# A change to a kernel

A Trainium2 kernel in raw Bass. Each change is traced through the code before it is run; then its result is given, and at the end why.

## The inputs

From the reference program:

~~~python
D_MODEL = 1024
BATCH = 1
SEQ = 128
DEPTH = 2
DEC_BATCH = 1
DEC_SEQ = 512
PAST_LEN = 128
GRID_W = 64
EPS = 1e-6
ML_HEADS = 4
ML_DIM = 64
ML_WIDTH = ML_HEADS * ML_DIM
ML_CHUNK = 128
CM_GROUPS = 4
CM_DIM = 64
CM_WIDTH = CM_GROUPS * CM_DIM
CM_CHUNK = 128
MLA_HEADS = 8
MLA_NOPE = 64
MLA_ROPE = 32
MLA_V = 64
MLA_Q_RANK = 256
MLA_KV_RANK = 256
MLA_WIDTH = MLA_HEADS * MLA_V
MLA_QBLOCK = 128
ROPE_AXIS = MLA_ROPE // 2
ROPE_THETA = 10000.0
MIX_WIDTH = ML_WIDTH + CM_WIDTH + MLA_WIDTH
IN_SPLITS = (ML_WIDTH, ML_WIDTH, ML_WIDTH, ML_WIDTH, ML_HEADS, ML_HEADS, ML_HEADS, ML_HEADS, CM_WIDTH, CM_WIDTH, MLA_Q_RANK, MLA_KV_RANK, MLA_ROPE)
IN_COLS = 4 * ML_WIDTH + 4 * ML_HEADS + 2 * CM_WIDTH + MLA_Q_RANK + MLA_KV_RANK + MLA_ROPE
PEER_HEADS = 8
PEER_NKEYS = 128
PEER_EXPERTS = PEER_NKEYS * PEER_NKEYS
PEER_DKEY = 256
PEER_TOPK = 16
PEER_TOKBLOCK = 128
kernel_name = 'hybrid_mlstm_sgu_mla_peer_diffusion_step'
~~~

The reference program's inputs, by name, type and shape:

~~~text
x_prompt: float32 [1, 128, 1024]
x_sample: float32 [1, 512, 1024]
c: float32 [1, 1024]
cache_mla_ckv: float32 [1, 2, 128, 256]
cache_mla_krope: float32 [1, 2, 128, 32]
state_mlstm_C: float32 [1, 2, 2, 4, 64, 64]
state_mlstm_n: float32 [1, 2, 2, 4, 64]
state_mlstm_m: float32 [1, 2, 2, 4]
c_ctx: float32 [1024]
norm1_g: float32 [2, 1024]
ada_w: float32 [2, 1024, 6144]
ada_b: float32 [2, 6144]
w_in: float32 [2, 1024, 2096]
mlstm_gate_b: float32 [2, 16]
cm_norm_g: float32 [2, 256]
cm_ws: float32 [2, 4, 128, 128]
cm_b: float32 [2, 4, 128]
mla_q_norm_g: float32 [2, 256]
mla_w_uq: float32 [2, 256, 768]
mla_kv_norm_g: float32 [2, 256]
mla_w_ukv: float32 [2, 256, 1024]
w_out: float32 [2, 1024, 1024]
norm2_g: float32 [2, 1024]
peer_w_q: float32 [2, 1024, 2048]
peer_subkeys: float32 [2, 2, 128, 128]
peer_u: float32 [2, 16384, 1024]
peer_v: float32 [2, 16384, 1024]
final_g: float32 [1024]
~~~

## The kernel

This version passes the check below. Parts that the changes do not touch are left out, as marked.

~~~python
import math
from contextlib import ExitStack
import numpy as np
import concourse.bass as bass
from concourse import mybir
F32 = mybir.dt.float32
F32R = mybir.dt.float32r
BF16 = mybir.dt.bfloat16
U32 = mybir.dt.uint32
ALU = mybir.AluOpType
ACT = mybir.ActivationFunctionType
AX = mybir.AxisListType
P = 128
D = 1024
KD = D // P
DEPTH = 2
DEPTH_RUN = DEPTH
NT = 5
T = NT * P
NS = 4
EPS = 1e-6
H = 4
HD = 64
AH = 8
ROPE = 32
QK = HD + ROPE
KT = NT + 1
SCALE = float(QK) ** -0.5
# ... lines 29 to 31 left out
NKEYS = 128
MASKED = -1e30
ROWS = 36
GB = 64
NB = T // GB
HOTS = 4
NG = 4
GROUPS = NKEYS // NG
# ... lines 40 to 42 left out
R_A, R_WK, R_WIN, R_EM = range(4)
def col(ap, n):
    return ap.unsqueeze(len(ap.shape)).to_broadcast(list(ap.shape) + [n])
# ... lines 46 to 49 left out
    def sem(self, name):
        s = self.nc.alloc_semaphore(name)
        self.sems.append(s)
        return s
# ... lines 54 to 60 left out
def build_program(nc, a, o, upto=99):
    K = Kernel(nc, a, o)
    ctx = ExitStack()
    dbg = o.get("dbg")
    def sb(name, shape, dt=F32, stack=ctx):
        return stack.enter_context(nc.sbuf_tensor(name, shape, dt))
# ... lines 67 to 76 left out
    ps = ctx.enter_context(nc.psum_tensor("ps", [P, 8, 512], F32))
    g_dram = nc.dram_tensor("g_dram", [2, 2, D], F32, kind="Internal").ap()
    gates_dram = nc.dram_tensor("gates_dram", [NB, P, NKEYS * GB], F32, kind="Internal").ap()
    def normalise(act, dve, pe, which, start):
        psum_ready, hT_taken_act, hT_taken_dve = start["tp"], start["ta"], start["td"]
        sh, sc = 2 * which, 2 * which + 1
        hT, xn = start["hT"], start["x_n"]
        if act is not None:
            for t in range(NT):
                act.activation(xn[:, 1, :], x[:, t, :], ACT.Square,
                               accum_out=ss[:, t:t + 1]).then_inc(start["sq"], 1)
                act.wait_ge(start["sq"], t + 1)
            act.activation(rstd[:, 0:NT], ss[:, 0:NT], ACT.Sqrt, bias=eps_col[:, 0:1], scale=1.0 / D).then_inc(start["rt"], 1)
            if "mod" in start:
                act.wait_ge(start["mod"], 4)
            for t in range(NT):
                c = 0 if t == 0 else 1
                act.wait_ge(psum_ready, t + 1)
                for k in range(4):
                    ins = act.activation(hT[:, k, t * P:(t + 1) * P], ps[:, 4 + 2 * (t % 2), k * P:(k + 1) * P],
                                         ACT.Identity, bias=modT[:, sh, k, c:c + 1], scale=modT[:, sc, k, c:c + 1])
                ins.then_inc(hT_taken_act, 1)
        if dve is not None:
# ... lines 100 to 108 left out
            for t in range(NT):
# ... lines 110 to 113 left out
                for k in range(4):
                    ins = dve.tensor_scalar(hT[:, 4 + k, t * P:(t + 1) * P],
# ... lines 116 to 134 left out
    def modulation_sems(prefix, new):
        return dict(slot=[new(f"{prefix}_slot{i}") for i in range(3)], bias=new(f"{prefix}_bias"),
                    psum=new(f"{prefix}_psum"), copied=new(f"{prefix}_copied"), spread=new(f"{prefix}_spread"),
                    taken=new(f"{prefix}_taken"), stored=[new(f"{prefix}_stored{i}") for i in range(2)])
    def modulation_loads(sp, m, ring, rows, ada, bias, slot_free):
        sp.dma_start(mod_bias[:, :, :], bias).then_inc(m["bias"], 16)
# ... lines 141 to 151 left out
        for half in range(2):
            sp.wait_ge(m["stored"][half], 32)
# ... lines 154 to 174 left out
    def modulation_copies(act, m, rows, after=None):
# ... lines 176 to 182 left out
        act.wait_ge(m["bias"], 16)
        copy(0)
        for j in range(CHUNKS):
            if j + 1 < CHUNKS:
                copy(j + 1)
            if not is_gate(j):
                n, kind, half = turned_before(j), j // 2, j % 2
                which = kind if kind < 2 else kind - 1
                act.wait_ge(m["spread"], n + 1)
                for i in range(4):
                    k = half * 4 + i
                    ins = act.activation(modT[:, which, k, :], ps[:, 6 + n % 2, 2 * i:2 * i + 2], ACT.Identity,
                                         bias=mod_bias[:, which, k:k + 1], scale=1.0)
# ... lines 196 to 229 left out
    hT = sb("hT", [P, KD, T], stack=s1)
# ... lines 231 to 234 left out
    ckvT = sb("ckvT", [P, 2, KT * P], stack=s1)
    krT = sb("krT", [QK, KT * P], stack=s1)
    cos_sin = sb("cos_sin", [QK, 2, NS * P], stack=s1)
# ... lines 238 to 248 left out
    v1 = sb("v1", [P, NT, H, HD + 1], stack=s4)
    bwd = xn[:, :, :].rearrange("p a b -> p (a b)")[:, 0:NT * 256].rearrange("p (t e) -> p t e", t=NT)
    rowq = sb("rowq", [ROWS, 4, T], stack=s4)
    r_i, r_e, r_f = rowq[:, R_A, :], rowq[:, R_WK, :], rowq[:, R_WIN, :]
    r_b = sb("r_b", [ROWS, T], stack=s4)
    r_u = sb("r_u", [ROWS, T], stack=s4)
    r_prev = sb("r_prev", [ROWS, NT], stack=s4)
    r_end = sb("r_end", [ROWS, NT], stack=s4)
    r_dec = sb("r_dec", [ROWS, NT], stack=s4)
    r_m = sb("r_m", [ROWS, 1], stack=s4)
    gate_b = sb("gate_b", [ROWS, 2], stack=s4)
    m0 = sb("m0", [ROWS, 1], stack=s4)
    sel8 = sb("sel8", [ROWS, 8, P], stack=s4)
    maskb = sb("maskb", [P, 2, P], stack=s4)
    cols = sb("cols", [P, 4 * NT, ROWS], stack=s4)
    dec = sb("dec", [P, 8, NT], stack=s4)
    cn = sb("cn", [P, 2, 6, 2, HD + 1], stack=s4)
    wT = sb("wT", [P, 2, 512], stack=s4)
    swT = sb("swT", [P, 2, 512], stack=s4)
    kw = sb("kw", [P, 2, 256], stack=s4)
    nd = sb("nd", [P, H, HD + 1], stack=s4)
    dd = sb("dd", [P, 2, H], stack=s4)
    wsT = sb("wsT", [P, H, P], stack=s4)
    cmb = sb("cmb", [P, H], stack=s4)
    normg = sb("normg", [P, 3, 256], stack=s4)
    s4.close()
# ... lines 275 to 281 stand in the diff
    wuq = sb("wuq", [P, 2, AH * QK], stack=s5)
    wqs = sb("wqs", [P, 2, AH * ROPE], stack=s5)
    wuk = sb("wuk", [P, 2, 512], stack=s5)
    wuv = sb("wuv", [P, 2, 512], stack=s5)
    rot = sb("rot", [QK, 2, 512], stack=s5)
    amax = sb("amax", [P, 4, 4], stack=s5)
    wout = sb("wout", [P, KD, 512], stack=s5)
    s5.close()
    s1.close()
    first_mod = modulation_sems("first_mod", K.nc.alloc_semaphore)
    ring = [wring[:, i, :, :] for i in range(3)]
    with nc.Block() as block:
        @block.sync
        def _(sp):
            modulation_loads(sp, first_mod, ring, xn[0:2, :, 0:512], a["ada_w"][DEPTH - 1], a["ada_bT"][DEPTH - 1],
                             lambda j: None)
        @block.tensor
        def _(pe):
            modulation_products(pe, first_mod, ring, xn[0:2, :, 0:512])
        @block.scalar
        def _(act):
            modulation_copies(act, first_mod, xn[0:2, :, 0:512])
    w_slot = [K.sem(f"w_slot{i}") for i in range(3)]
    a_load = K.sem("a_load")
    g_load = K.sem("g_load")
    mod_final = K.sem("mod_final")
    n1 = dict(tp=K.sem("n1_psum"), ta=K.sem("n1_act"), td=K.sem("n1_dve"), sq=K.sem("n1_sq"), rt=K.sem("n1_root"),
              xn=K.sem("n1_xn"), mod=mod_final, hT=hT, x_n=xn)
# ... lines 310 to 312 left out
    def project(l):
        with nc.Block() as block:
# ... lines 315 to 327 left out
            def _(pe):
# ... lines 329 to 335 left out
                for c in range(4):
                    pe.wait_ge(w_slot[c % 3], 16 * (c // 3 + 1))
                    for t in range(NT):
                        bank_free()
                        wide = 512 if c < 3 else 256
                        for k in range(KD):
                            ins = pe.matmul(ps[:, n % 4, 0:wide], hT[:, k, t * P:(t + 1) * P],
# ... lines 343 to 345 left out
                for b in range(2):
                    for lo, wide in ((0, 512), (512, 128)):
                        bank_free()
                        for k in range(KD):
                            ins = pe.matmul(ps[:, n % 4, 0:wide], wring[:, 3 % 3, k, 256 + b * P:256 + (b + 1) * P],
                                            hT[:, k, lo:lo + wide], start=(k == 0), stop=(k == KD - 1))
# ... lines 352 to 354 left out
                for t in range(NT):
                    bank_free()
                    for k in range(KD):
                        ins = pe.matmul(ps[:, n % 4, 0:SMALL], hT[:, k, t * P:(t + 1) * P], wsmall[:, k, :],
# ... lines 359 to 362 left out
            def _(act):
# ... lines 364 to 373 left out
                for b in range(2):
                    for lo, wide in ((0, 512), (512, 128)):
                        act.wait_ge(proj_psum, n + 1)
                        act.activation(mqT[:, b, lo:lo + wide], ps[:, n % 4, 0:wide], ACT.Copy).then_inc(proj_taken, 1)
# ... lines 378 to 384 left out
            def _(dve):
# ... lines 386 to 394 left out
                for g, gate in enumerate((gate1, gate2)):
                    dve.tensor_tensor(gate[:, :, :], gate[:, :, :], mixed[:, g, :].unsqueeze(1).to_broadcast([P, 2, D]), ALU.add)
# ... lines 397 to 428 left out
    def mixers(l):
        with nc.Block() as block:
            @block.sync
            def _(sp):
                loads = [(gate_b[:, :], a["gate_b"][l]), (m0[:, :], a["m0"][l]), (sel8[:, :, :], a["sel8"]),
                         (maskb[:, :, :], a["maskb"]), (wsT[:, :, :], a["wsT"][l]), (cmb[:, :], a["cmb"][l]),
                         (normg[:, :, :], a["normg"][l].partition_broadcast(P)), (cn[:, :, 1, :, :], a["cn0"][l]),
                         (ckvT[:, :, P:2 * P], a["cacheT"][l]), (krT[HD:QK, P:2 * P], a["kr_cacheT"][l]),
                         (cos_sin[HD:QK, :, :], a["cos_sin"])]
# ... lines 438 to 448 left out
            def _(pe):
                pe.wait_ge(b_load, 16 * 11)
                for t in range(NT):
# ... lines 452 to 459 left out
                    pe.transpose(ps[0:QK, b + 1, 2 * P:3 * P], small[:, t, 8:8 + QK], ident[:, :])
                    pe.transpose(ps[0:QK, b + 1, 3 * P:4 * P], small[:, t, 8 + ROPE:8 + ROPE + QK],
# ... lines 462 to 469 left out
                for t in range(NT):
                    if t >= 2:
                        pe.wait_ge(sgu_taken, t - 1)
                    for g in range(H):
# ... lines 474 to 493 left out
                def weights_and_scores(n):
# ... lines 495 to 498 left out
                    for m in range(H):
# ... lines 500 to 502 left out
                        ins = pe.matmul(at_m, sel8[:, d * H + h, :], r_u[:, span], start=False, stop=True)
# ... lines 504 to 506 left out
                    for m in range(H):
# ... lines 508 to 513 left out
                for n in range(2 * NT):
# ... lines 515 to 523 left out
                    for m in range(H):
# ... lines 525 to 529 left out
                    for m in range(H):
# ... lines 531 to 535 left out
                    if s < NT - 1:
# ... lines 537 to 539 left out
                        for m in range(H):
# ... lines 541 to 546 left out
            def _(act):
                act.activation(proj[:, :, MO, :], proj[:, :, MO, :], ACT.Sigmoid).then_inc(sig_done, 1)
                for t in range(NT):
                    ins = act.activation(v1[:, t, :, 0:HD], proj[:, t, MV, :].rearrange("p (h e) -> p h e", h=H), ACT.Copy)
                ins.then_inc(v1_ready, 1)
                for t in range(NT):
                    for i, c in enumerate((CV, CQ, CKV)):
                        act.activation(nd[:, :, 0:HD], proj[:, t, c, :].rearrange("p (h e) -> p h e", h=H), ACT.Square,
                                       accum_out=ss[:, 3 * t + i:3 * t + i + 1]).then_inc(sq15, 1)
                        act.wait_ge(sq15, 3 * t + i + 1)
                act.activation(rstd[:, 0:15], ss[:, 0:15], ACT.Sqrt, bias=eps_col[:, 0:1], scale=1.0 / 256).then_inc(root15, 1)
# ... lines 558 to 564 left out
                act.activation(r_e[:, :], r_e[:, :], ACT.Ln, bias=1.0).then_inc(log_ready, 1)
# ... lines 566 to 577 left out
                for n in range(2 * NT):
# ... lines 579 to 583 left out
                    for m in range(H):
                        h = (m % 2) * 2 + m // 2
                        ins = act.activation(wT[:, d, m * P:(m + 1) * P], ps[:, d, m * P:(m + 1) * P], ACT.Exp,
                                             bias=cols[:, R_A * NT + t, 32 * d + h:32 * d + h + 1])
                    ins.then_inc(w_exp, 1)
            @block.vector
            def _(dve):
# ... lines 591 to 599 left out
                for t in range(NT):
# ... lines 601 to 605 left out
                    if t == 0:
                        link(dve.tensor_copy(krT[HD:QK, 0:P], ps[HD:QK, b, 2 * P:3 * P]))
                    else:
                        pos = slice((t - 1) * P, t * P)
                        key = slice((t + 1) * P, (t + 2) * P)
                        link(dve.tensor_tensor(krT[HD:QK, key], ps[HD:QK, b, 2 * P:3 * P], cos_sin[HD:QK, 0, pos], ALU.mult))
                        link(dve.tensor_tensor(xn[HD:QK, 1, 0:P], ps[HD:QK, b, 3 * P:4 * P], cos_sin[HD:QK, 1, pos], ALU.mult))
                        link(dve.tensor_tensor(krT[HD:QK, key], krT[HD:QK, key], xn[HD:QK, 1, 0:P], ALU.add))
# ... lines 614 to 624 left out
                fwd, bwd_rows = slice(0, H), slice(32, 32 + H)
                for lo, hi in ((0, P), (P, T)):
                    dve.tensor_tensor_scan(r_b[fwd, lo:hi], one_col[fwd, :].to_broadcast([H, hi - lo]), r_f[fwd, lo:hi], 0.0, ALU.mult, ALU.add)
                    rv = slice(hi - 1, lo - 1 if lo else None, -1)
                    link(dve.tensor_tensor_scan(r_b[bwd_rows, rv], one_col[bwd_rows, :].to_broadcast([H, hi - lo]), r_f[bwd_rows, rv], 0.0,
                                                ALU.mult, ALU.add))
                link(dve.tensor_tensor(rowq[:, R_A, :], r_i[:, :], r_b[:, :], ALU.subtract))
                for lo, hi in ((0, P), (P, T)):
                    rv = slice(hi - 1, lo - 1 if lo else None, -1)
                    dve.tensor_tensor_scan(r_u[fwd, lo:hi], rowq[fwd, R_A, lo:hi], rowq[fwd, R_A, lo:hi],
                                           m0[fwd, 0:1] if lo else 0.0, ALU.max, ALU.max)
                    link(dve.tensor_tensor_scan(r_u[bwd_rows, rv], rowq[bwd_rows, R_A, rv], rowq[bwd_rows, R_A, rv],
                                                m0[bwd_rows, 0:1] if lo else 0.0, ALU.max, ALU.max))
                dve.tensor_copy(r_prev[fwd, 1:2], m0[fwd, :])
                dve.tensor_copy(r_prev[fwd, 2:NT], r_u[fwd, 2 * P - 1:T - P:P])
                dve.tensor_copy(r_end[fwd, :], r_u[fwd, P - 1:T:P])
                dve.tensor_copy(r_prev[bwd_rows, NT - 1:NT], m0[bwd_rows, :])
                dve.tensor_copy(r_prev[bwd_rows, 1:NT - 1], r_u[bwd_rows, 2 * P:T:P])
                dve.tensor_copy(r_end[bwd_rows, :], r_u[bwd_rows, 0:T:P])
                dve.tensor_tensor(r_m[fwd, :], r_b[fwd, P - 1:P], r_u[fwd, P - 1:P], ALU.add)
                link(dve.tensor_tensor(r_m[bwd_rows, :], r_b[bwd_rows, 0:1], r_u[bwd_rows, 0:1], ALU.add))
                def tiles(ap):
                    return ap.rearrange("p (t s) -> p t s", t=NT)
                dve.tensor_tensor(tiles(rowq[:, R_WK, :]), tiles(rowq[:, R_A, :]), col(r_end[:, :], P), ALU.subtract)
                dve.tensor_tensor(tiles(rowq[:, R_WIN, :]), col(r_prev[:, :], P), tiles(r_u[:, :]), ALU.subtract)
                dve.scalar_tensor_tensor(rowq[:, R_EM, :], r_b[:, :], -1.0, r_u[:, :], ALU.mult, ALU.subtract)
                link(dve.tensor_tensor(r_dec[:, :], r_prev[:, :], r_end[:, :], ALU.subtract))
                link(dve.tensor_scalar(r_u[:, :], r_u[:, :], -1.0, None, ALU.mult))
                dve.sem_inc(rows_in, 1)
                for t in range(NT):
                    dve.wait_ge(sgu_psum, t + 1)
                    for g in range(H):
                        span = slice(g * HD, (g + 1) * HD)
                        ins = dve.scalar_tensor_tensor(mixed[:, t, 256 + g * HD:256 + (g + 1) * HD], ps[:, 6 + t % 2, span],
                                                       cmb[:, g:g + 1], proj[:, t, CU, span], ALU.add, ALU.mult)
                    ins.then_inc(sgu_taken, 1)
                dve.wait_ge(cols_psum, 1)
                link(dve.tensor_copy(cols[:, 0:2 * NT, :], ps[:, 0, 0:2 * NT * ROWS].rearrange("p (a b) -> p a b", b=ROWS)))
                link(dve.tensor_copy(cols[:, 2 * NT:, :], ps[:, 1, 0:2 * NT * ROWS].rearrange("p (a b) -> p a b", b=ROWS)))
                link(dve.tensor_copy(dec[:, :, :], ps[:, 2, 0:8 * NT].rearrange("p (a b) -> p a b", b=NT)))
                dve.sem_inc(cols_taken, 1)
                for n in range(2 * NT):
                    s, d = n // 2, n % 2
                    t = s if d == 0 else (NT - s) % NT
                    dve.wait_ge(w_exp, n + 1)
                    dve.wait_ge(st_psum, n + 1)
                    if n >= 2:
                        dve.wait_ge(nd_psum, n - 1)
                    pair = lambda ap: ap.rearrange("p (a b) -> p a b", a=2)
                    dve.scalar_tensor_tensor(pair(swT[:, d, :]), ps[:, 2:4, 0:2 * P], HD ** -0.5, pair(wT[:, d, :]),
                                             ALU.mult, ALU.mult).then_inc(sw_ready, 1)
                    heads = lambda ap: ap.rearrange("p (h e) -> p h e", h=H)
                    if s < NT - 1:
                        if n >= 2:
                            dve.wait_ge(c_psum, n - 1)
                        dve.scalar_tensor_tensor(heads(kw[:, d, :]), heads(proj[:, t, MK, :]), HD ** -0.5,
                                                 col(cols[:, R_WK * NT + t, 32 * d:32 * d + H], HD), ALU.mult,
                                                 ALU.mult).then_inc(kw_ready, 1)
                    dve.wait_ge(nd_psum, n + 1)
                    win = cols[:, R_WIN * NT + t, 32 * d:32 * d + H].rearrange("p (b a) -> p a b", a=2)
                    link(dve.tensor_tensor(nd[:, :, :].rearrange("p (b a) e -> p a b e", a=2),
                                           ps[:, 5:7, 0:2 * (HD + 1)].rearrange("p a (b e) -> p a b e", b=2),
                                           col(win, HD + 1), ALU.mult))
                    link(dve.tensor_tensor(nd[:, :, :], ps[:, 4, 0:H * (HD + 1)].rearrange("p (h e) -> p h e", h=H),
                                           nd[:, :, :], ALU.add))
                    dve.sem_inc(nd_taken, 1)
                    link(dve.scalar_tensor_tensor(dd[:, 0, :], nd[:, :, HD], -1.0, nd[:, :, HD], ALU.mult, ALU.max))
                    link(dve.tensor_tensor(dd[:, 1, :], dd[:, 0, :], cols[:, R_EM * NT + t, 32 * d:32 * d + H], ALU.max))
                    link(dve.reciprocal(dd[:, 0, :], dd[:, 1, :]))
                    out = mixed[:, t, 0:256] if d == 0 else bwd[:, t, :]
                    link(dve.tensor_tensor(heads(out), nd[:, :, 0:HD], col(dd[:, 0, :], HD), ALU.mult))
                    if s < NT - 1:
                        dve.wait_ge(c_psum, n + 1)
                        to = 5 if s == 0 else s + 1
                        for m in range(H):
                            hp, hh = m // 2, m % 2
                            h = hh * 2 + hp
                            part = slice(hp * HD, (hp + 1) * HD)
                            ins = dve.scalar_tensor_tensor(cn[part, d, to, hh, :], cn[part, d, s, hh, :],
                                                           dec[part, d * H + h, t:t + 1],
                                                           ps[part, 7, hh * (HD + 1):(hh + 1) * (HD + 1)], ALU.mult, ALU.add)
                        ins.then_inc(c_ready, 1)
                link(dve.tensor_tensor(mixed[:, :, 0:256], mixed[:, :, 0:256], bwd[:, :, :], ALU.add))
                dve.wait_ge(sig_done, 1)
                link(dve.tensor_tensor(mixed[:, :, 0:256], mixed[:, :, 0:256], proj[:, :, MO, :], ALU.mult))
        if upto >= 3:
            attention(l)
    c_load = K.sem("c_load")
    wout_slot = K.sem("wout_slot")
    q_psum = K.sem("q_psum")
    q_act = K.sem("q_act")
    q_dve = K.sem("q_dve")
    k_psum = K.sem("k_psum")
    k_act = K.sem("k_act")
    kr_ready = K.sem("kr_ready")
    v_psum = K.sem("v_psum")
    v_dve = K.sem("v_dve")
    s_psum = K.sem("s_psum")
    max_ready = K.sem("max_ready")
    p_ready = K.sem("p_ready")
    pt_psum = K.sem("pt_psum")
    pt_taken = K.sem("pt_taken")
    o_psum = K.sem("o_psum")
    o_taken = K.sem("o_taken")
    mt_psum = K.sem("mt_psum")
    mt_taken = K.sem("mt_taken")
    y_psum = K.sem("y_psum")
    y_taken = K.sem("y_taken")
    c_chain = K.sem("c_chain")
    def attention(l):
        units = [(h, t) for h in range(AH) for t in range(NT)]
        def keys(t):
            return (0, P, [0]) if t == 0 else (P, KT * P, list(range(1, KT)))
        with nc.Block() as block:
            @block.sync
            def _(sp):
                sp.dma_start(wuq[:, :, :], a["wuq"][l]).then_inc(c_load, 16)
                sp.dma_start(wqs[:, :, :], a["wqs"][l]).then_inc(c_load, 16)
# ... lines 743 to 750 stand in the diff
                for h in range(AH):
                    b = 3 * (h % 2)
                    if h >= 2:
                        pe.wait_ge(q_act, h - 1)
                        pe.wait_ge(q_dve, h - 1)
                    for k in range(2):
                        pe.matmul(ps[0:QK, b, :], wuq[:, k, h * QK:(h + 1) * QK], cqT[:, k, P:T], start=(k == 0), stop=(k == 1))
                    for k in range(2):
                        pe.matmul(ps[0:QK, b + 1, 0:P], wuq[:, k, h * QK:(h + 1) * QK], cqT[:, k, 0:P], start=(k == 0), stop=(k == 1))
                    for k in range(2):
                        ins = pe.matmul(ps[HD:QK, b + 2, :], wqs[:, k, h * ROPE:(h + 1) * ROPE], cqT[:, k, P:T],
                                        start=(k == 0), stop=(k == 1))
                    ins.then_inc(q_psum, 1)
                pe.wait_ge(q_act, AH)
                pe.wait_ge(q_dve, AH)
                for h in range(AH):
                    b = 2 * (h % 2)
                    if h >= 2:
                        pe.wait_ge(k_act, h - 1)
                    for k in range(2):
                        pe.matmul(ps[0:HD, b, :], wuk[:, k, h * HD:(h + 1) * HD], ckvT[:, k, 0:512], start=(k == 0), stop=(k == 1))
                    for k in range(2):
                        ins = pe.matmul(ps[0:HD, b + 1, 0:256], wuk[:, k, h * HD:(h + 1) * HD], ckvT[:, k, 512:768],
                                        start=(k == 0), stop=(k == 1))
                    ins.then_inc(k_psum, 1)
                for t in range(KT):
                    if t >= 2:
                        pe.wait_ge(v_dve, t - 1)
                    for k in range(2):
                        ins = pe.matmul(ps[:, 4 + t % 2, :], ckvT[:, k, t * P:(t + 1) * P], wuv[:, k, :], start=(k == 0), stop=(k == 1))
                    ins.then_inc(v_psum, 1)
                pe.wait_ge(k_act, AH)
                pe.wait_ge(v_dve, KT)
                pe.wait_ge(kr_ready, 1)
                def scores(n):
                    h, t = units[n]
                    lo, hi, _ = keys(t)
                    b = 2 * (n % 2)
                    if n >= 2:
# ... lines 790 to 798 stand in the diff
                    pe.wait_ge(p_ready, n + 1)
                    if n >= 1:
                        pe.wait_ge(pt_taken, n)
                    for i in range(len(keys(t)[2])):
                        ins = pe.transpose(ps[:, 4 + i // 4, (i % 4) * P:(i % 4 + 1) * P], prob[:, n % 2, i * P:(i + 1) * P], ident[:, :])
                    ins.then_inc(pt_psum, 1)
                def attend(n):
                    h, t = units[n]
                    pe.wait_ge(pt_taken, n + 1)
                    if n >= 2:
                        pe.wait_ge(o_taken, n - 1)
                    tiles = keys(t)[2]
                    for i, kt in enumerate(tiles):
                        ins = pe.matmul(ps[:, 6 + n % 2, 0:HD], probT[:, n % 2, i * P:(i + 1) * P], val[:, kt, h * HD:(h + 1) * HD],
                                        start=(i == 0), stop=(i == len(tiles) - 1))
                    ins.then_inc(o_psum, 1)
                scores(0)
                for n in range(len(units)):
                    if n + 1 < len(units):
                        scores(n + 1)
                    turn(n)
                    if n >= 1:
                        attend(n - 1)
                attend(len(units) - 1)
                pe.wait_ge(o_taken, len(units))
                for t in range(NT):
                    if t >= 2:
                        pe.wait_ge(mt_taken, t - 1)
                    for k in range(KD):
                        ins = pe.transpose(ps[:, 2 * (t % 2) + k // 4, (k % 4) * P:(k % 4 + 1) * P], mixed[:, t, k * P:(k + 1) * P], ident[:, :])
                    ins.then_inc(mt_psum, 1)
                pe.wait_ge(mt_taken, NT)
                for half in range(2):
                    pe.wait_ge(wout_slot, 16 * (half + 1))
                    for t in range(NT):
                        n = half * NT + t
# ... lines 835 to 841 stand in the diff
            def _(act):
                for h in range(AH):
                    b = 3 * (h % 2)
                    act.wait_ge(q_psum, h + 1)
                    act.activation(qT[0:HD, h, P:T], ps[0:HD, b, :], ACT.Copy)
                    act.activation(qT[:, h, 0:P], ps[0:QK, b + 1, 0:P], ACT.Copy).then_inc(q_act, 1)
                for h in range(AH):
                    b = 2 * (h % 2)
                    act.wait_ge(k_psum, h + 1)
                    act.activation(kT[0:HD, h, 0:512], ps[0:HD, b, :], ACT.Copy)
                    act.activation(kT[0:HD, h, 512:768], ps[0:HD, b + 1, 0:256], ACT.Copy).then_inc(k_act, 1)
                for n, (h, t) in enumerate(units):
                    lo, hi, _ = keys(t)
                    act.wait_ge(max_ready, n + 1)
                    if n >= 2:
                        act.wait_ge(pt_psum, n - 1)
                    act.activation(prob[:, n % 2, 0:hi - lo],
                                   ps[:, 2 * (n % 2):2 * (n % 2) + 2, :].rearrange("p a b -> p (a b)")[:, 0:hi - lo], ACT.Exp,
                                   bias=amax[:, n % 4, 1:2], scale=SCALE, accum_out=amax[:, n % 4, 2:3]).then_inc(p_ready, 1)
                for t in range(NT):
                    act.wait_ge(mt_psum, t + 1)
                    b = 2 * (t % 2)
                    act.activation(hT[:, :, t * P:(t + 1) * P], ps[:, b:b + 2, :].rearrange("p a (c d) -> p (a c) d", d=P),
                                   ACT.Copy).then_inc(mt_taken, 1)
            @block.vector
            def _(dve):
                link = chain_of(dve, c_chain)
                for h in range(AH):
                    b = 3 * (h % 2)
                    dve.wait_ge(q_psum, h + 1)
                    link(dve.tensor_tensor(rot[HD:QK, 0, :], ps[HD:QK, b, :], cos_sin[HD:QK, 0, :], ALU.mult))
                    link(dve.tensor_tensor(rot[HD:QK, 1, :], ps[HD:QK, b + 2, :], cos_sin[HD:QK, 1, :], ALU.mult))
                    dve.tensor_tensor(qT[HD:QK, h, P:T], rot[HD:QK, 0, :], rot[HD:QK, 1, :], ALU.add).then_inc(q_dve, 1)
                    dve.wait_ge(q_dve, h + 1)
                dve.tensor_copy(kT[HD:QK, :, :], krT[HD:QK, :].unsqueeze(1).to_broadcast([ROPE, AH, KT * P])).then_inc(kr_ready, 1)
                for t in range(KT):
                    dve.wait_ge(v_psum, t + 1)
                    dve.tensor_copy(val[:, t, :], ps[:, 4 + t % 2, :]).then_inc(v_dve, 1)
                def maxima(n):
                    h, t = units[n]
                    lo, hi, _ = keys(t)
                    dve.wait_ge(s_psum, n + 1)
                    if n >= 4:
                        dve.wait_ge(o_taken, n - 3)
                    link(dve.tensor_reduce(amax[:, n % 4, 0:1],
                                           ps[:, 2 * (n % 2):2 * (n % 2) + 2, :].rearrange("p a b -> p (a b)")[:, 0:hi - lo], AX.X, ALU.max))
# ... lines 888 to 895 left out
                def finish(n):
# ... lines 897 to 900 left out
                    dve.tensor_scalar(mixed[:, t, 512 + h * HD:512 + (h + 1) * HD], ps[:, 6 + n % 2, 0:HD],
                                      amax[:, n % 4, 3:4], None, ALU.mult).then_inc(o_taken, 1)
                    dve.wait_ge(o_taken, n + 1)
# ... lines 904 to 911 left out
                for half in range(2):
                    for t in range(NT):
                        n, v = half * NT + t, (0 if t == 0 else 1)
                        span = slice(half * 512, (half + 1) * 512)
                        dve.wait_ge(y_psum, n + 1)
# ... lines 917 to 928 left out
    skT = sb("skT", [P, 2, NKEYS], stack=s7)
# ... lines 930 to 933 left out
    rest1 = sb("rest1", [P, NT, NKEYS], stack=s7)
# ... lines 935 to 946 left out
    iota = sb("iota", [P, NKEYS], stack=s8)
    stage = sb("stage", [P, 3, 2 * GB], stack=s8)
    hot1 = sb("hot1", [P, HOTS, 4, NKEYS], stack=s8)
    hot2 = sb("hot2", [P, HOTS, 4, NKEYS], stack=s8)
    gmat = sb("gmat", [P, 2, NKEYS, GB], stack=s8)
# ... lines 952 to 968 left out
    n2 = dict(tp=K.sem("n2_psum"), ta=K.sem("n2_act"), td=K.sem("n2_dve"), sq=K.sem("n2_sq"), rt=K.sem("n2_root"),
              xn=K.sem("n2_xn"), hT=h2T, x_n=xn2)
# ... lines 971 to 989 left out
    def retrieve(l):
        ring2 = [wq[:, 0, :, :], wq[:, 1, :, :], h2T[:, :, 0:512]]
        rows2 = xn2[0:2, :, 0:512]
        with nc.Block() as block:
# ... lines 994 to 1008 left out
            def _(pe):
# ... lines 1010 to 1013 left out
                def query(j):
                    c = j // 4
                    pe.wait_ge(wq_slot[c % 2], 16 * (c // 2 + 1))
                    for half in range(2):
                        n = 2 * j + half
                        if n >= 2:
                            pe.wait_ge(pq_taken, n - 1)
                        for k in range(KD):
                            ins = pe.matmul(ps[:, half, 0:HALF], wq[:, c % 2, k, (j % 4) * P:(j % 4 + 1) * P],
                                            h2T[:, k, half * HALF:(half + 1) * HALF], start=(k == 0), stop=(k == KD - 1))
# ... lines 1024 to 1047 left out
            def _(act):
# ... lines 1049 to 1053 left out
                for n in range(4 * RH):
                    j, half = n // 2, n % 2
# ... lines 1056 to 1058 left out
                    act.activation(pqT[:, j % 2, half * HALF:(half + 1) * HALF], ps[:, half, 0:HALF], ACT.Copy).then_inc(pq_taken, 1)
# ... lines 1060 to 1070 left out
            def _(dve):
# ... lines 1072 to 1103 left out
                for j in range(2 * RH):
                    h, half = j // 2, j % 2
                    b = 2 + 2 * (j % 2)
                    dve.wait_ge(sc_psum, j + 1)
                    top16(lambda t: ps[:, b + t // 4, (t % 4) * P:(t % 4 + 1) * P], lambda t: topv[:, t, h, half, :],
                          lambda t: topi[:, t, h, half, :], lambda t: rest1[:, t, :], "rest1")
                    dve.wait_ge(top_step, step[0])
                    dve.sem_inc(sc_taken, 1)
                    if half == 1 and h >= 1:
# ... lines 1113 to 1118 left out
                link(dve.tensor_tensor(best[:, :, :, :].rearrange("p t h s -> p (t h) s"),
                                       best[:, :, :, :].rearrange("p t h s -> p (t h) s"),
                                       col(gsum[:, 0, :, :].rearrange("p t h -> p (t h)"), TOP), ALU.subtract))
# ... lines 1122 to 1125 left out
                def one_hot(u):
                    t, half = u // 2, u % 2
                    if u >= 3:
                        dve.wait_ge(picked, u - 2)
                    dve.tensor_tensor(hot[:, u % 3, :, :], col(posf[:, half, t, :], TOP),
                                      iota16[:, :].unsqueeze(1).to_broadcast([P, SLOTS, TOP]), ALU.is_equal).then_inc(hot_ready, 1)
                one_hot(0)
                one_hot(1)
                for u in range(2 * NT):
                    if u + 2 < 2 * NT:
                        one_hot(u + 2)
                    if u == 7:
# ... lines 1138 to 1141 left out
                        link(dve.tensor_tensor(best[:, :, :, :].rearrange("p t h s -> p (t h) s"),
                                               best[:, :, :, :].rearrange("p t h s -> p (t h) s"),
                                               col(gsum[:, 1, :, :].rearrange("p t h -> p (t h)"), TOP), ALU.mult))
# ... lines 1145 to 1148 left out
            def _(pool):
                for h in range(RH):
# ... lines 1151 to 1153 left out
                    for t in range(NT):
                        ins = pool.tensor_tensor(cand[:, h % 2, t, :].rearrange("p (i j) -> p i j", i=TOP),
                                                 col(topv[:, t, h, 0, :], TOP),
                                                 topv[:, t, h, 1, :].unsqueeze(1).to_broadcast([P, TOP, TOP]), ALU.add)
                    ins.then_inc(cand_ready, 1)
                for u in range(2 * NT):
                    t, half = u // 2, u % 2
                    pool.wait_ge(hot_ready, u + 1)
                    at = hot[:, u % 3, :, :].rearrange("p (h s) j -> p h s j", h=RH)
                    pool.tensor_tensor(at, at, topf[:, t, :, half, :].unsqueeze(2).to_broadcast([P, RH, TOP, TOP]),
# ... lines 1164 to 1167 left out
    hots_pool = K.sem("hots_pool")
    hots_act = K.sem("hots_act")
    far = K.sem("far")
    pool_quads = K.sem("pool_quads")
    hots_used = K.sem("hots_used")
    gm_taken = K.sem("gm_taken")
    gm_stored = [K.sem(f"gm_stored{i}") for i in range(2)]
    def gate_matrices(l):
        quads = GB // 4
        turns = NB // 2
        with nc.Block() as block:
            @block.sync
            def _(sp):
                sp.dma_start(iota[:, :], a["iota"]).then_inc(e_load, 16)
                with sp.Fori(0, turns) as i:
                    for b in range(2):
                        sp.wait_ge(gm_taken, i * (2 * quads) + (b + 1) * quads + 8)
                        sp.dma_start(gates_dram[i * 2 + b], gmat[:, b, :, :].rearrange("p a b -> p (a b)")).then_inc(gm_stored[b], 16)
                for b in range(2):
                    sp.wait_ge(gm_stored[b], 16 * turns + 16)
            @block.vector
            def _(dve):
                dve.wait_ge(e_load, 16)
                dve.sem_inc(staged, 1)
                with dve.Fori(0, turns) as i:
                    dve.tensor_copy(stage[:, :, :], slots[:, :, bass.ds(i * (2 * GB), 2 * GB)]).then_inc(staged, 1)
                    dve.wait_ge(staged, i + 2)
                    for q in range(2 * quads):
                        s = q % HOTS
# ... lines 1197 to 1204 stand in the diff
                    dve.wait_ge(hots_ready, i * (2 * quads) + 2 * quads)
                    dve.wait_ge(hots_pool, i * (2 * quads) + 2 * quads)
                    dve.wait_ge(hots_act, i * (2 * quads) + 2 * quads)
            @block.gpsimd
            def _(pool):
                pool.wait_ge(e_load, 16)
                with pool.Fori(0, turns) as i:
                    pool.wait_ge(staged, i + 2)
# ... lines 1213 to 1222 stand in the diff
                with pe.Fori(0, turns) as i:
                    for q in range(2 * quads):
                        s = q % HOTS
                        pe.wait_ge(hots_ready, i * (2 * quads) + q + 1)
                        pe.wait_ge(hots_pool, i * (2 * quads) + q + 1)
                        pe.wait_ge(hots_act, i * (2 * quads) + q + 1)
                        pe.wait_ge(gm_taken, i * (2 * quads) + q + 1)
                        for r in range(4):
                            ins = pe.matmul(ps[:, q % 8, r * P:(r + 1) * P], hot2[:, s, r, :], hot1[:, s, r, :], start=True, stop=True)
                        ins.then_inc(hots_used, 1)
            @block.scalar
            def _(act):
                act.sem_inc(gm_taken, 8)
                act.sem_inc(gm_stored[0], 16)
                act.sem_inc(gm_stored[1], 16)
                act.wait_ge(e_load, 16)
                with act.Fori(0, turns) as i:
                    def gather(n):
                        b, q = n // quads, n % quads
                        if q == 0:
                            act.wait_ge(gm_stored[b], i * 16 + 16)
                        act.wait_ge(hots_used, i * (2 * quads) + n + 1 + HOTS)
                        act.activation(gmat[:, b, :, q * 4:(q + 1) * 4], ps[:, n % 8, :].rearrange("p (t k) -> p k t", t=4),
# ... lines 1246 to 1254 stand in the diff
                        act.activation(row, row, ACT.Relu, bias=one_col[:, 0:1], scale=-1.0).then_inc(hots_act, 1)
                    gather(2 * quads - 2)
                    gather(2 * quads - 1)
    u_in = [K.sem(f"u_in{i}") for i in range(2)]
    v_in = [K.sem(f"v_in{i}") for i in range(2)]
    g_in = [K.sem(f"g_in{i}") for i in range(2)]
    u_high = K.sem("u_high")
    u_split = K.sem("u_split")
    v_high = K.sem("v_high")
    v_split = K.sem("v_split")
    hid_psum = K.sem("hid_psum")
    hid_act = K.sem("hid_act")
    gated = K.sem("gated")
    a_high = K.sem("a_high")
    a_ready = K.sem("a_ready")
    out_psum = K.sem("out_psum")
    y_added = K.sem("y_added")
    f_chain = K.sem("f_chain")
    UNITS = 2 * NT
    PASSES = ((0, 0), (0, 1), (1, 0))
    def experts(l):
        with nc.Block() as block:
            @block.sync
            def _(sp):
                def load_u(g, j):
                    sp.wait_ge(u_split, g * NG + j + 1)
# ... lines 1281 to 1302 left out
            def _(pe):
                pe.sem_inc(hid_psum, 2)
                pe.sem_inc(out_psum, 2 * UNITS)
                def hidden(g):
                    for j in range(NG):
# ... lines 1308 to 1310 left out
                        for half in range(2):
                            for k in range(KD):
                                for n, (wl, hl) in enumerate(PASSES):
                                    ins = pe.matmul(ps[:, 2 * (j % 2) + half, 0:HALF], (u_hi, u_lo)[wl][:, j % 2, k, :],
                                                    (h_hi, h_lo)[hl][:, k, half * HALF:(half + 1) * HALF],
                                                    start=(k == 0 and n == 0), stop=(k == KD - 1 and n == 2))
                        ins.then_inc(hid_psum, 1)
                def outputs(g, p):
                    pe.wait_ge(v_split, g * NG + NG + 2)
                    pe.wait_ge(a_ready, g * NG + NG)
                    for c in range(UNITS):
                        t, half = c // 2, c % 2
                        pe.wait_ge(y_added, g * UNITS + c + 1)
                        for j in range(NG):
                            for n, (al, vl) in enumerate(PASSES):
                                ins = pe.matmul(ps[:, 4 + (2 * p + c) % 4, :], (a_hi, a_lo)[al][:, p, j, t * P:(t + 1) * P],
                                                (v_hi, v_lo)[vl][:, j, half * 512:(half + 1) * 512],
# ... lines 1328 to 1381 left out
            def _(dve):
# ... lines 1383 to 1390 left out
                def gate(g, p, first=False):
                    for j in range(NG):
# ... lines 1393 to 1397 left out
                        for half in range(2):
                            at = ps[:, b + half, 0:HALF].rearrange("p (b t) -> p b t", t=GB)
                            ins = dve.tensor_tensor(at, at, gt[:, q, half * (NB // 2):(half + 1) * (NB // 2), j % 2, :], ALU.mult)
# ... lines 1401 to 1404 left out
                def add(g, p):
                    for c in range(UNITS):
                        t, half = c // 2, c % 2
                        dve.wait_ge(out_psum, g * UNITS + c + 1 + 2 * UNITS)
                        span = slice(half * 512, (half + 1) * 512)
# ... lines 1410 to 1439 left out
    with nc.Block() as block:
# ... lines 1441 to 1448 left out
        def _(act):
            for t in range(NT):
                act.activation(squares[:, :], x[:, t, :], ACT.Square, accum_out=ss[:, t:t + 1]).then_inc(f_sq, 1)
                act.wait_ge(f_sq, t + 1)
            act.activation(rstd[:, 0:NT], ss[:, 0:NT], ACT.Sqrt, bias=eps_col[:, 0:1], scale=1.0 / D).then_inc(f_sq, 1)
# ... lines 1454 to 1463 left out
def constants():
# ... lines 1465 to 1469 left out
    for d in range(2):
        for h in range(H):
            sel8[32 * d + h, d * H + h] = 1.0
# ... lines 1473 to 1475 left out
    row, column = (position // grid_w).astype(f), (position % grid_w).astype(f)
    ang = np.concatenate([row[None] * freqs[:, None]] * 2 + [column[None] * freqs[:, None]] * 2).astype(f)
# ... lines 1478 to 1480 left out
    return {
        "ident": eye, "maskb": maskb, "sel8": sel8, "cos_sin": cos_sin,
        "iota": np.tile(np.arange(NKEYS, dtype=f), (P, 1)),
# ... lines 1484 to 1491 left out
def lay_out(x_prompt, x_sample, c, cache_mla_ckv, cache_mla_krope, state_mlstm_C, state_mlstm_n, state_mlstm_m,
            c_ctx, norm1_g, ada_w, ada_b, w_in, mlstm_gate_b, cm_norm_g, cm_ws, cm_b, mla_q_norm_g, mla_w_uq,
            mla_kv_norm_g, mla_w_ukv, w_out, norm2_g, peer_w_q, peer_subkeys, peer_u, peer_v, final_g):
# ... lines 1495 to 1511 left out
    uq = mla_w_uq.reshape(L, 256, AH, QK)
    ukv = mla_w_ukv.reshape(L, 256, AH, 2 * HD)
    def halves(w):
        return np.ascontiguousarray(w.reshape(L, 2, P, -1).transpose(0, 2, 1, 3))
    return {
# ... lines 1517 to 1531 left out
        "w_out": blocks(w_out, 512), "wq": blocks(peer_w_q, 512),
        "skT": peer_subkeys.transpose(0, 3, 1, 2),
        "u": peer_u.reshape(L, NKEYS, NKEYS, KD, P).transpose(0, 1, 4, 3, 2),
        "v": peer_v.reshape(L, NKEYS, NKEYS, D),
# ... lines 1536 to 1540 left out
def kernel(**inputs):
# ... lines 1542 to 1549 left out
    cn = r["out_cn"].reshape(DEPTH, 2, HD, 2, 2, HD + 1).transpose(0, 3, 4, 1, 2, 5).reshape(DEPTH, 2, H, HD, HD + 1)
# ... lines 1551 to 1555 left out
~~~

## The check

Each version is built for the chip and then run in the instruction-level simulator with its race detector on. The run must end, and the outputs must be finite and agree with the reference within bounds. A version can fail by a data race, a semaphore race, a deadlock, NaN or inf, wrong values, a read of memory that it has not written, or a refusal by the build. The simulator fills memory that was never written with NaN and refuses most reads of bytes that still belong to an earlier tile.

## Change 1, to the kernel above

~~~diff
--- before.py
+++ after.py
@@ -275,7 +275,7 @@
     s2.close()
     s5 = ExitStack()
     qT = sb("qT", [QK, AH, T], stack=s5)
-    kT = sb("kT", [QK, AH, KT * P], stack=s5)
+    kT = sb("kT", [P, AH, KT * P], stack=s5)
     val = sb("val", [P, KT, 512], stack=s5)
     prob = sb("prob", [P, 2, T], stack=s5)
     probT = sb("probT", [P, 2, T], stack=s5)
@@ -743,8 +743,8 @@
                 sp.dma_start(wuk[:, :, :], a["wuk"][l]).then_inc(c_load, 16)
                 sp.dma_start(wuv[:, :, :], a["wuv"][l]).then_inc(c_load, 16)
                 sp.dma_start(wout[:, :, :], a["w_out"][l, 0]).then_inc(wout_slot, 16)
-                sp.wait_ge(y_psum, NT)
-                sp.dma_start(wout[:, :, :], a["w_out"][l, 1]).then_inc(wout_slot, 16)
+                sp.wait_ge(o_taken, AH * NT)
+                sp.dma_start(kT[:, :, 0:512], a["w_out"][l, 1]).then_inc(wout_slot, 16)
             @block.tensor
             def _(pe):
                 pe.wait_ge(c_load, 64)
@@ -790,9 +790,9 @@
                         pe.wait_ge(p_ready, n - 1)
                     q = qT[:, h, t * P:(t + 1) * P]
                     mid = min(hi, lo + 512)
-                    ins = pe.matmul(ps[:, b, 0:mid - lo], q, kT[:, h, lo:mid], start=True, stop=True)
+                    ins = pe.matmul(ps[:, b, 0:mid - lo], q, kT[0:QK, h, lo:mid], start=True, stop=True)
                     if hi > mid:
-                        ins = pe.matmul(ps[:, b + 1, 0:hi - mid], q, kT[:, h, mid:hi], start=True, stop=True)
+                        ins = pe.matmul(ps[:, b + 1, 0:hi - mid], q, kT[0:QK, h, mid:hi], start=True, stop=True)
                     ins.then_inc(s_psum, 1)
                 def turn(n):
                     h, t = units[n]
@@ -835,7 +835,7 @@
                         if n >= 2:
                             pe.wait_ge(y_taken, n - 1)
                         for k in range(KD):
-                            ins = pe.matmul(ps[:, 4 + n % 2, :], hT[:, k, t * P:(t + 1) * P], wout[:, k, :],
+                            ins = pe.matmul(ps[:, 4 + n % 2, :], hT[:, k, t * P:(t + 1) * P], (wout[:, k, :], kT[:, k, 0:512])[half],
                                             start=(k == 0), stop=(k == KD - 1))
                         ins.then_inc(y_psum, 1)
             @block.scalar
@@ -1197,8 +1197,6 @@
                         dve.wait_ge(hots_used, i * (2 * quads) + q + 1)
                         for r in range(4):
                             n = q * 4 + r
-                            if r == 0:
-                                dve.tensor_scalar(hot2[:, s, r, :], iota[:, :], stage[:, 1, n:n + 1], None, ALU.is_equal)
                             ins = dve.tensor_scalar(hot1[:, s, r, :], iota[:, :], stage[:, 0, n:n + 1], stage[:, 2, n:n + 1],
                                                     ALU.is_equal, ALU.mult)
                         ins.then_inc(hots_ready, 1)
@@ -1213,10 +1211,8 @@
                     for q in range(2 * quads):
                         pool.wait_ge(hots_used, i * (2 * quads) + q + 1)
                         pool.sem_inc(pool_quads, 1)
-                        for r in range(2, 4):
-                            n = q * 4 + r
-                            ins = pool.tensor_scalar(hot2[:, q % HOTS, r, :], iota[:, :], stage[:, 1, n:n + 1], None, ALU.is_equal)
-                        ins.then_inc(hots_pool, 1)
+                        pool.tensor_tensor(hot2[:, q % HOTS, 0:3, :], iota[:, :].unsqueeze(1).to_broadcast([P, 3, NKEYS]),
+                                           col(stage[:, 1, q * 4:q * 4 + 3], NKEYS), ALU.is_equal).then_inc(hots_pool, 1)
             @block.tensor
             def _(pe):
                 pe.sem_inc(hots_used, HOTS)
@@ -1246,9 +1242,9 @@
                                        ACT.Copy).then_inc(gm_taken, 1)
                     act.wait_ge(staged, i + 2)
                     for q in range(2 * quads):
-                        row = hot2[:, q % HOTS, 1, :]
+                        row = hot2[:, q % HOTS, 3, :]
                         act.wait_ge(hots_used, i * (2 * quads) + q + 1)
-                        act.activation(row, iota[:, :], ACT.Square, bias=stage[:, 1, q * 4 + 1:q * 4 + 2], scale=-1.0).then_inc(far, 1)
+                        act.activation(row, iota[:, :], ACT.Square, bias=stage[:, 1, q * 4 + 3:q * 4 + 4], scale=-1.0).then_inc(far, 1)
                         if q >= 2:
                             gather(q - 2)
                         act.wait_ge(far, i * (2 * quads) + q + 1)
~~~

### Trace

1. The diff, in order.
 - `kT` grows from `[QK, ...]` to `[P, AH, KT*P]`.
 - On the sync queue, the second `w_out` load changes its wait from `y_psum` at `NT` to `o_taken` at `AH * NT`. Its destination changes from `wout` to `kT[:, :, 0:512]`, and it still increments `wout_slot` by 16.
 - Both score matmuls slice `kT[0:QK, ...]`.
 - The output projection picks `wout` for half 0 and `kT` for half 1.
 - In `gate_matrices`, DVE stops writing `hot2` row 0.
 - Pool writes `hot2` rows 0:3 with one `tensor_tensor` and increments `hots_pool`.
 - ACT moves from row 1 to row 3 and from column `q*4+1` to `q*4+3` of `stage`.

2. Shape and space of `kT`. The free size is 8 * 768 * 4 = 24576 bytes per partition, before and after. An SBUF tensor with fewer partitions still reserves its bytes on all 128, so nothing grows. Partitions 96 to 127 belonged to the same reservation. Closed.

3. Score operands. `q = qT[:, h, ...]` has 96 partitions. `kT[0:QK, h, lo:mid]` has 96 as well, so the contraction matches. ACT writes `kT[0:HD]`, DVE writes `kT[HD:QK]`, and PE waits `k_act` at 8 and `kr_ready` at 1 before scoring. Rows 96 to 127 are not read here.

4. Shape of the second load. `wout` is `[P, KD, 512]` and the same source slice form filled it. `kT[:, :, 0:512]` is `[128, 8, 512]`, with `AH` = `KD` = 8. Its last dimension is contiguous in runs of 2048 bytes. In half 1, `kT[:, k, 0:512]` with k = 0..7 covers exactly what the load writes, and partitions 96 to 127 are written by the DMA.

5. Can the load overwrite keys still being read? `units` has 8 * 5 = 40 entries, and `o_taken` reaches 40 when DVE has finished n = 39. DVE's `finish(39)` takes the output of `attend(39)`, whose `ins.then_inc(o_psum, 1)` comes after `scores(39)` in PE program order. The Trainium skill's TensorE page says matmuls start and complete in program order. `maxima(39)` also waits `s_psum` at 40 on DVE. All readers of `kT` are therefore done at `o_taken` = 40, and its writers finished before `scores(0)`. The data hazard is closed. The lines of `finish` that wait `o_psum` are left out, but `o_taken` is the count PE itself uses before reusing the banks.

6. Does each projection half wait for its own load? PE runs `pe.wait_ge(wout_slot, 16 * (half + 1))`: 16 for half 0, 32 for half 1. Two DMAs feed that semaphore: A into `wout`, +16, and B into `kT`, +16.
 - Before the change, B was issued after `y_psum` reached 5. PE incremented `y_psum` only after its wait on `wout_slot` at 16, so A had landed fully before B could start.
 - After the change, B is issued after `o_taken` = 40.

7. What orders A's completion before B's issue now? The sync queue issues A, then runs `sp.wait_ge(o_taken, AH * NT)`. The chain behind `o_taken` goes through `c_load` at 64, `q_psum`, `k_psum`, `s_psum`, `p_ready`, `pt_taken` and `o_psum`. The four `c_load` DMAs are separate transfers, and none of them is A. `scores`, `turn` and `attend` read `qT`, `kT`, `prob`, `probT` and `val`, never `wout`. The first wait on `wout_slot` comes after `pe.wait_ge(mt_taken, NT)`, which is later than `o_taken` = 40. No printed line waits for A before B starts.

8. Could queue order close it? Both DMAs are issued from sync. The Trainium skill's DMA page states that completion is not FIFO per issuing engine, since each transfer spreads over up to 16 engines that each post +1. It warns that two DMAs in flight on one semaphore can let a wait pass before the first has landed. With A missing some engines' increments and B supplying those counts, `wout_slot` reaches 16 while part of `wout` is stale. Half 0 then reads `wout[:, k, :]`.
 The long attention phase makes that timing unlikely, but elapsed time is not an ordering. The wait at 16 can be met by either DMA's increments. The wait at 32 is sound, since it is the total of both. This one stays open as a fault.

9. Coverage of the `gate_matrices` one-hots. `quads` = 16, so q runs 0..31. Pool writes rows 0, 1, 2 from `stage` columns 4q..4q+2, and ACT writes row 3 from 4q+3. At q = 0 the columns are 0..2 and 3. At q = 15 they are 60..62 and 63, and at q = 31 they are 124..126 and 127, inside 2 * GB = 128. `hot1` keeps all four rows on DVE.

10. Pool operands. The output is `[P, 3, 128]`, `iota` broadcast is `[P, 3, 128]`, and `col(stage[:, 1, q*4:q*4+3], 128)` is `[P, 3, 128]`. All are fp32 in SBUF, so the rule against PSUM on this engine is met. Each Q7 core reads only its own partitions, so no cross-core hazard arises.

11. `gate_matrices` ordering. Pool waits `staged` at i+2 and `hots_used` at 32i+q+1. With `HOTS` = 4 preloaded, q = 4 at i = 0 needs 5, which is the matmul of q = 0 done with slot 0. ACT has the same wait before row 3, and its Relu waits `far` at 32i+q+1. PE waits `hots_ready`, `hots_pool` and `hots_act`, each at 32i+q+1, with one increment per q from each engine. DVE's end-of-turn waits on `hots_pool` and `hots_act` at 32i+32 protect `stage` from the next copy. The removed DVE instruction carried no wait or increment, as `ins` was always the `hot1` one. Closed.

12. Values of row 3: Square gives (stage - iota)^2, and Relu of 1 minus it gives 1 at equality and 0 for other integers. Same formula as the old row 1.

13. Weighing. The one-hot split and the aliasing of `kT` hold. The lost link is `y_psum` at `NT`, which also kept A and B apart on `wout_slot`. The forecast is that the race detector reports the wait at 16, since either load's increments can satisfy it. This ambiguity is present on every schedule, while stale data in `wout` would need unusual timing.

Verdict before the run: it fails with a semaphore race (chance of passing: 12 in 100).

### Result

The version was refused by the build.

~~~text
AssertionError: tensor_tensor on nc.gpsimd: is_equal with in0 dt.float32, in1 dt.float32 and out dt.float32 has no Pool-engine datapath: with a floating-point out the Pool engine runs only pow, or add, subtract and mult on floating-point inputs (neuron-cc: NCC_IBIR766 "the Pool engine only supports pow/add/subtract/mult for float TensorTensor", or NCC_IXCG966 / NCC_IXCG083 when in0 is a 32- or 64-bit integer); use nc.vector.tensor_tensor
  line 1426, in build_program: layer(l)
  line 226, in layer: gate_matrices(l)
  line 1206, in gate_matrices: @block.gpsimd
  line 1214, in _: pool.tensor_tensor(hot2[:, q % HOTS, 0:3, :], iota[:, :].unsqueeze(1).to_broadcast([P, 3, NKEYS]),
~~~

## Trying a fix

The message refuses `is_equal` in `tensor_tensor` on `nc.gpsimd` with fp32 inputs and output: Pool runs only pow, add, subtract and mult there. Change 1 set this off by folding `hot2` rows 0:3 into one `pool.tensor_tensor`; the earlier Pool rows used `tensor_scalar` with `is_equal` and built. To keep the new split, a repair keeps three rows on Pool and one `hots_pool` increment per quad, so three `tensor_scalar` calls suit; moving to DVE would undo the split. The two other printed `pool.tensor_tensor` calls lie outside the change. The build stopped before the run, so step 8's fault is still there: load B starts at `o_taken` 40 without load A's 16 on `wout_slot`. A sync wait for that 16 before issuing B closes it.

~~~diff
--- before.py
+++ after.py
@@ -745,4 +745,5 @@
                 sp.dma_start(wout[:, :, :], a["w_out"][l, 0]).then_inc(wout_slot, 16)
                 sp.wait_ge(o_taken, AH * NT)
+                sp.wait_ge(wout_slot, 16)
                 sp.dma_start(kT[:, :, 0:512], a["w_out"][l, 1]).then_inc(wout_slot, 16)
             @block.tensor
@@ -1212,6 +1213,8 @@
                         pool.wait_ge(hots_used, i * (2 * quads) + q + 1)
                         pool.sem_inc(pool_quads, 1)
-                        pool.tensor_tensor(hot2[:, q % HOTS, 0:3, :], iota[:, :].unsqueeze(1).to_broadcast([P, 3, NKEYS]),
-                                           col(stage[:, 1, q * 4:q * 4 + 3], NKEYS), ALU.is_equal).then_inc(hots_pool, 1)
+                        for r in range(3):
+                            n = q * 4 + r
+                            ins = pool.tensor_scalar(hot2[:, q % HOTS, r, :], iota[:, :], stage[:, 1, n:n + 1], None, ALU.is_equal)
+                        ins.then_inc(hots_pool, 1)
             @block.tensor
             def _(pe):
~~~

The three Pool instructions have the form that built before, cover rows 0 to 2, and leave row 3 to ACT, with 32 increments of `hots_pool` per turn. The new sync wait needs only load A, already issued, so it cannot deadlock; it puts B's increments after those that PE's wait at 16 counts. The remaining risk is an unprinted reader or a semaphore count in left-out lines, or a hazard on the reused `kT`; the printed ordering weighs clearly for a pass. Chance of passing: 90 in 100.

The patched version passed the check.

The run confirms that the three `tensor_scalar` calls build and that the patched version meets the check; it was not run on a chip. The patch cures the refusal and keeps the new row split, giving up the single merged Pool instruction. The wait on `wout_slot` supplies the order that step 8 finds missing, but no run was made without it, so neither that race nor the need for the wait is shown by a run.

## Why change 1 failed

The deciding rule is about the instruction form, and it comes from the build's message: on Pool, a two-tensor operation with a floating-point output excludes compares. `iota`, `stage` and `hot2` are fp32 by the default of `sb`, so the new instruction falls under it, and the assertion fires while `gate_matrices` is being built, before any semaphore is simulated.

Before the change, Pool compared through `pool.tensor_scalar(..., stage[:, 1, n:n + 1], None, ALU.is_equal)`, which takes one column of `stage` per instruction. Merging three rows needs three columns at once, and that forced the other form.

On a chip. The build refuses this version, so no program exists and nothing reaches a chip.

The trace in hindsight. Step 10 went wrong. It tested the new `tensor_tensor` for shape, dtype, SBUF placement ("the rule against PSUM on this engine is met") and core partitions. It never asked whether `is_equal`, legal in the Pool `tensor_scalar`, is legal in the Pool `tensor_tensor`. Step 13 repeats the error when it says that the one-hot split holds, and the verdict names a semaphore race where the result is a build refusal.

The printed code gave a warning sign: on Pool, `is_equal` stood only in `tensor_scalar`, and the one earlier `pool.tensor_tensor` whose operation is printed uses `ALU.add`; the `is_equal` form with two tensors stood on `dve` in `one_hot`. That contrast raises the question, though it does not settle it.

Steps 6 to 8 describe a separate fault on `wout_slot`. Load B's increments are ordered neither after PE's wait at 16 nor after load A's increments, which that wait is meant to count. The old wait on `y_psum` gave that order. The patched version restores it with `sp.wait_ge(wout_slot, 16)` before load B. The refusal came before any race report, so no run showed this fault.

To carry over. When a Pool `tensor_scalar` is merged into a `tensor_tensor`, check the ALU operation with its dtypes against what that instruction form allows on Pool, as well as shapes and memory. Here `is_equal` on fp32 built in the first form, while the second, with a floating-point output, runs only pow, add, subtract and mult.
